# A change to a kernel

A Trainium2 kernel in raw Bass. Each change is traced through the code before it is run; then its result is given, and at the end why.

## The inputs

From the reference program:

~~~python
D_MODEL = 2048
BATCH = 1
SEQ = 256
DEPTH = 1
MLA_HEADS = 8
MLA_Q_RANK = 512
MLA_KV_RANK = 256
MLA_NOPE_DIM = 128
MLA_ROPE_DIM = 64
MLA_V_DIM = 128
MLA_QK_DIM = MLA_NOPE_DIM + MLA_ROPE_DIM
MLA_Q_BLOCK = 128
MOBA_HEADS = 8
MOBA_HEAD_DIM = 128
MOBA_BLOCK = 256
MOBA_TOPK = 3
MOBA_Q_CHUNK = 32
MLA_WIDTH = MLA_HEADS * MLA_V_DIM
MOBA_WIDTH = MOBA_HEADS * MOBA_HEAD_DIM
MIX_WIDTH = MLA_WIDTH + MOBA_WIDTH
IN_SPLITS = (MLA_Q_RANK, MLA_KV_RANK, MLA_ROPE_DIM, MOBA_WIDTH, MOBA_WIDTH, MOBA_WIDTH)
IN_PROJ_DIM = sum(IN_SPLITS)
FFN_DIM = 5632
ROPE_THETA = 10000.0
NORM_EPS = 1e-6
NEG_INF = -1e30
kernel_name = "hymba_mla_moba_macaron_block"
_drawn_inputs = setup_inputs
def setup_inputs(seed: int = 0) -> dict:
    key = jax.random.key(seed)
    ks = jax.random.split(key, 24)
    def w(k, fan_in, fan_out):
        return jax.random.normal(k, (DEPTH, fan_in, fan_out), jnp.float32) * fan_in ** -0.5
    def g(k, n):
        return 1.0 + 0.02 * jax.random.normal(k, (DEPTH, n), jnp.float32)
    return {
        "x": jax.random.normal(ks[0], (BATCH, SEQ, D_MODEL), jnp.float32),
        "ffn1_pre_g": g(ks[1], D_MODEL),
        "ffn1_w_gate": w(ks[2], D_MODEL, FFN_DIM),
        "ffn1_w_up": w(ks[3], D_MODEL, FFN_DIM),
        "ffn1_w_down": w(ks[4], FFN_DIM, D_MODEL),
        "ffn1_post_g": g(ks[5], D_MODEL),
        "mix_pre_g": g(ks[6], D_MODEL),
        "w_in": w(ks[7], D_MODEL, IN_PROJ_DIM),
        "mla_q_norm_g": g(ks[8], MLA_Q_RANK),
        "mla_kv_norm_g": g(ks[9], MLA_KV_RANK),
        "mla_w_uq": w(ks[10], MLA_Q_RANK, MLA_HEADS * MLA_QK_DIM),
        "mla_w_ukv": w(ks[11], MLA_KV_RANK, MLA_HEADS * (MLA_NOPE_DIM + MLA_V_DIM)),
        "mla_out_g": g(ks[12], MLA_WIDTH),
        "moba_out_g": g(ks[13], MOBA_WIDTH),
        "w_out": w(ks[14], MIX_WIDTH, D_MODEL),
        "mix_post_g": g(ks[15], D_MODEL),
        "ffn2_pre_g": g(ks[16], D_MODEL),
        "ffn2_w_gate": w(ks[17], D_MODEL, FFN_DIM),
        "ffn2_w_up": w(ks[18], D_MODEL, FFN_DIM),
        "ffn2_w_down": w(ks[19], FFN_DIM, D_MODEL),
        "ffn2_post_g": g(ks[20], D_MODEL),
    }
def setup_inputs(seed=0):
    import zlib
    import numpy as np
    out = dict(_drawn_inputs(seed))
    spreads = {}
    factors = {'ffn1_pre_g': 3.056,
     'ffn1_post_g': 4.423,
     'mla_q_norm_g': 6.387,
     'mla_kv_norm_g': 4.056,
     'mla_out_g': 22.667,
     'moba_out_g': 21.73,
     'mix_post_g': 10.629,
     'ffn2_pre_g': 19.875,
     'ffn2_post_g': 35.069}
    for name, (base, spread) in spreads.items():
        noise = np.random.default_rng([zlib.crc32(name.encode()), seed]).standard_normal(out[name].shape)
        drawn = base * np.exp(spread * noise) if base else spread * noise
        out[name] = __import__('jax').numpy.asarray(drawn.astype(out[name].dtype))
    for name, factor in factors.items():
        out[name] = (out[name] * factor).astype(out[name].dtype)
    return out
~~~

## The kernel

This version passes the check below. Parts that the changes do not touch are left out, as marked.

~~~python
from collections import namedtuple
from contextlib import ExitStack
import numpy as np
import concourse.bass as bass
from concourse import mybir
P = 128
TILES = 2
TOKENS = P * TILES
D = 2048
DC = D // P
FFN = 5632
FB = 256
N_FB = FFN // FB
FC = FFN // P
HEADS = 8
HD = 128
ROPE = 64
Q_RANK, KV_RANK = 512, 256
QC, KVC = Q_RANK // P, KV_RANK // P
BANK = 512
RAW = 4
PIECE = 2048
WARM = 20
ALIGN_PAD = 1920
EPS = 1e-6
MASKED = -1e30
MOBA_SCALE = float(HD) ** -0.5
MLA_SCALE = float(HD + ROPE) ** -0.5
IN_BLOCKS, UQ_BLOCKS, UKV_BLOCKS, OUT_BLOCKS = 8, 4, 4, 4
LAT = KV_RANK + ROPE
UQ_WIDTH = 2 * (HD + ROPE)
GU1 = 0
DOWN1 = GU1 + 4 * N_FB
IN = DOWN1 + FC
UQ = IN + 4 * IN_BLOCKS
UKV = UQ + UQ_BLOCKS
OUT = UKV + UKV_BLOCKS
GU2 = OUT + 4 * OUT_BLOCKS
DOWN2 = GU2 + 4 * N_FB
PIECES = DOWN2 + FC
HALF = FC // 2
B_GU1 = 0
B_IN = B_GU1 + N_FB
B_UQ = B_IN + IN_BLOCKS
B_UKV = B_UQ + UQ_BLOCKS
B_OUT = B_UKV + UKV_BLOCKS
B_GU2 = B_OUT
T_GU1 = 0
T_CQ = T_GU1 + N_FB
T_CKV = T_CQ + 1
T_QK = T_CKV + 1
T_UQ = T_QK + 4
T_UKV = T_UQ + UQ_BLOCKS
T_GU2 = T_UKV + UKV_BLOCKS
K_GU1 = T_GU1
K_QK, K_UQ, K_UKV, K_GU2 = T_QK - 1, T_UQ - 1, T_UKV - 1, T_GU2 - 1
G_Q, G_KV = 4 * DC, 4 * DC + QC
G_ROWS = 4 * DC + QC + KVC
VAR_STEPS, LAST_SUMS = 2 * (1 + 2 + 1 + 1 + 1 + 1 + 1 + OUT_BLOCKS + 1 + 1), 28
MOBA_TAB, MLA_TAB = 3 * HD // 2, 3 * ROPE // 2
(R_PRE1, R_POST1, R_PRE_MIX, R_Q, R_KV, R_MOBA, R_MLA, R_POST_MIX, R_PRE2, R_POST2) = range(10)
ALU = mybir.AluOpType
ACT = mybir.ActivationFunctionType
F32 = mybir.dt.float32
F32R = mybir.dt.float32r
BF16 = mybir.dt.bfloat16
Piece = namedtuple("Piece", "index slot fills split")
def piece(first, i=0, step=0):
    return Piece(first + step * i, first % RAW, first // RAW + (step // RAW) * i, first % 2)
def build_layer(nc, x, xT_in, stream, gains, post_gains, rope, out):
    ctx = ExitStack()
    with ctx:
        def sb(name, shape, dt=F32, stack=ctx):
            return stack.enter_context(nc.sbuf_tensor(name, shape, dt))
        def sem(name):
            return ctx.enter_context(nc.semaphore(name))
        sb("align_pad", [P, ALIGN_PAD // 4])
        rows = sb("rows", [P, TILES, D])
        raw = sb("raw", [P, RAW, PIECE])
        w_hi = sb("w_hi", [P, 2, PIECE], F32R)
        w_lo = sb("w_lo", [P, 2, PIECE], F32R)
        with ExitStack() as s:
            act_hi = sb("act_hi", [P, DC, TOKENS], F32R, s)
            act_lo = sb("act_lo", [P, DC, TOKENS], F32R, s)
# ... lines 85 to 102 left out
            silu = sb("silu", [P, TILES, FB], F32, s)
            hid = sb("hid", [P, TILES, FB], F32, s)
        with ExitStack() as s:
            sb("junk_at", [P, 2, 2, 2, TOKENS], F32, s)
            junk = sb("junk", [P, D], BF16, s)
        lat_hi = sb("lat_hi", [P, QC + KVC, TOKENS], F32R)
        lat_lo = sb("lat_lo", [P, QC + KVC, TOKENS], F32R)
        with ExitStack() as s:
            xT = sb("xT", [P, DC, TOKENS], F32, s)
        with ExitStack() as s:
            scaled = sb("scaled", [P, TILES, D], F32, s)
        with ExitStack() as s:
            lat = sb("lat", [P, TILES, Q_RANK + KV_RANK + ROPE], F32, s)
# ... lines 116 to 119 left out
        rot_a = sb("rot_a", [P, BANK])
        rot_b = sb("rot_b", [P, BANK])
        tab_r = sb("tab_r", [P, TILES, MOBA_TAB])
        gain_row = sb("gain_row", [P, D])
        ident = sb("ident", [P, P])
        mask = sb("mask", [P, 2 * P])
        gain = sb("gain", [P, G_ROWS])
# ... lines 127 to 130 left out
        rs = sb("rs", [P, 10, TILES])
        minus_half = sb("minus_half", [P, TILES])
        peak = sb("peak", [P, 2, TILES])
        shift = sb("shift", [P, 2, TILES])
        total = sb("total", [P, 2, TILES])
        rtotal = sb("rtotal", [P, 2, TILES])
        junk_mix = probs[:, 0, 0:256].bitcast(BF16)
        banks = ctx.enter_context(nc.psum_tensor("banks", [P, 8, BANK], F32))
        xT_landed = [sem(f"xT_landed{k}") for k in range(4)]
        rows_landed = [sem(f"rows_landed{t}") for t in range(TILES)]
        gains_landed = sem("gains_landed")
        tab_landed = sem("tab_landed")
        gain_row_landed = sem("gain_row_landed")
        raw_landed = [sem(f"raw_landed{s}") for s in range(RAW)]
# ... lines 145 to 148 left out
        hi_ready = sem("hi_ready")
        lo_ready = sem("lo_ready")
        hid_hi_ready = sem("hid_hi_ready")
        piece_used = sem("piece_used")
# ... lines 153 to 160 left out
        silu_ready = sem("silu_ready")
        taken = sem("taken")
        turned = sem("turned")
        kept = sem("kept")
# ... lines 165 to 169 left out
        first_landed = sem("first_landed")
        chunk_hi_ready = sem("chunk_hi_ready")
        chunk_lo_ready = sem("chunk_lo_ready")
        y_scaled = sem("y_scaled")
        last_bank_done = sem("last_bank_done")
        last_hid_ready = sem("last_hid_ready")
        last_hi_ready = sem("last_hi_ready")
# ... lines 177 to 190 left out
        def cut(t, slot, chunks, width):
            return t[:, slot, 0:chunks * width].rearrange("p (c n) -> p c n", c=chunks)
        def result(block, t):
            return banks[:, 2 * (block % 2) + t, :]
        def tile_of(t):
            return slice(t * P, (t + 1) * P)
        def quarter(k):
            return slice(k * BANK, (k + 1) * BANK)
        def down_banks(half, t):
            return ((6, 0), (2, 4))[half][t]
# ... lines 201 to 206 left out
            return act_hi[:, c, :], act_lo[:, c, :]
        def turned_chunk(turn, c):
            return xT[:, c, :] if turn == 0 else turn_at(turn, c // 4, c % 4)
        def rs_of(job, t=TILES - 1):
            return TILES * job + t + 1
        block = ctx.enter_context(nc.Block())
        @block.sync
        def _(sp):
# ... lines 215 to 217 left out
            def load(pc, width=PIECE):
                raw_free(pc)
                sp.dma_start(raw[:, pc.slot, 0:width], stream[bass.ds(pc.index, 1), :, 0:width]
                             .rearrange("o p n -> (o p) n")).then_inc(raw_landed[pc.slot], 16)
            def load_from(first, end):
                with sp.Fori(0, (end - first) // RAW) as i:
                    for n in range(RAW):
                        load(piece(first + n, i, RAW))
            def load_gain_row(n, uses):
                sp.wait_ge(y_scaled, uses)
                sp.dma_start(gain_row[:, :], post_gains[n, :].partition_broadcast(P)).then_inc(gain_row_landed, 16)
            sp.dma_start(raw[:, 0, 0:PIECE // 2], stream[0, :, 0:PIECE // 2]).then_inc(first_landed, 16)
# ... lines 230 to 235 left out
            for n in range(RAW, 2 * RAW):
                load(piece(n))
                if n - RAW < TILES:
                    sp.dma_start(rows[:, n - RAW, :], x_dram[:, n - RAW, :]).then_inc(rows_landed[n - RAW], 16)
            sp.dma_start(gain_row[:, :], post_gains[0, :].partition_broadcast(P)).then_inc(gain_row_landed, 16)
            sp.dma_start(tab[:, :, :], rope.rearrange("(t p) n -> p t n", p=P)).then_inc(tab_landed, 16)
            load_from(2 * RAW, IN + 4)
            for n in range(4, 8):
                load(piece(IN + n), 4 * LAT)
            load_from(IN + 8, IN + 12)
# ... lines 246 to 248 left out
                load(piece(UQ + n), QC * UQ_WIDTH)
            for n in range(UKV_BLOCKS):
                load(piece(UKV + n), KVC * BANK)
            load_from(OUT, GU2 + 4)
            load_gain_row(2, 4 + 2 * OUT_BLOCKS)
            load_from(GU2 + 4, PIECES)
            for t in range(TILES):
                for k in range(4):
                    sp.wait_ge(rows_ready, 24 + 4 * t + k + 1)
# ... lines 258 to 306 left out
        def _(act):
# ... lines 308 to 329 left out
            def gate(stage, b, parity):
                first, job = (B_GU1, R_PRE1) if stage == GU1 else (B_GU2, R_PRE2)
                if not (isinstance(b, int) and b == 0):
                    act.wait_ge(taken, 2 * first + 2 * b)
                for t in range(TILES):
                    nc.scalar.activation(silu[:, t, :], result(parity, t)[:, 0:FB], ACT.Silu,
                                         scale=rs[:, job, t:t + 1]).then_inc(silu_ready, 1)
            def keep_hidden(stage, b):
                first = T_GU1 if stage == GU1 else T_GU2
                act.wait_ge(turned, first + b + 1)
                nc.scalar.copy(hidT[:, bass.ds(2 * b, 2), :],
                               banks[:, 4, :].rearrange("p (c n) -> p c n", c=2)).then_inc(kept, 1)
            def gate_up(stage, turn):
# ... lines 343 to 380 left out
                gate(stage, 0, 0)
                take_high(piece(stage + 6))
                take_high(piece(stage + 7))
                keep_hidden(stage, 0)
                with act.Fori(0, (N_FB - 2) // 2) as n:
                    for e in range(2):
                        for i in range(4):
                            take_high(piece(stage + 8 + 4 * e + i, n, 8))
                            if i == 1:
                                gate(stage, 2 * n + (e + 1), (e + 1) % 2)
                        keep_hidden(stage, 2 * n + (e + 1))
            def take_high_down(pc, n):
                act.wait_ge(raw_landed[pc.slot], 16 * (pc.fills + 1))
                act.wait_ge(piece_used, pc.index - 1)
                nc.scalar.activation(w_hi[:, pc.split, :], raw[:, pc.slot, :], ACT.Copy).then_inc(hi_ready, 1)
                nc.scalar.copy(hid_split[:, pc.split, 0], hidT[:, bass.ds(2 * n, 2), :]).then_inc(hid_hi_ready, 1)
# ... lines 397 to 417 left out
            def down(gu_stage, stage):
                take_high_down(piece(stage), 0)
                take_high_down(piece(stage + 1), 1)
                gate(gu_stage, N_FB - 1, 1)
                keep_hidden(gu_stage, N_FB - 1)
                with act.Fori(0, (HALF - 2) // 4) as i:
                    for n in range(2, 6):
                        take_high_down(piece(stage + n, i, 4), 4 * i + n)
# ... lines 426 to 598 left out
        def _(dve):
            def take_low(pc, width=PIECE):
                dve.wait_ge(hi_ready, pc.index + 1)
                nc.vector.tensor_tensor(w_lo[:, pc.split, 0:width], raw[:, pc.slot, 0:width],
                                        w_hi[:, pc.split, 0:width], ALU.subtract).then_inc(lo_ready, 1)
# ... lines 604 to 613 left out
            def multiply_hidden(stage, b, parity):
# ... lines 615 to 617 left out
                for t in range(TILES):
                    dve.wait_ge(silu_ready, b * 2 + (2 * before + t + 1))
                    nc.vector.scalar_tensor_tensor(
                        out=hid[:, t, :], in0=result(parity, t)[:, FB:], scalar=rs[:, job, t:t + 1],
                        in1=silu[:, t, :], op0=ALU.mult, op1=ALU.mult).then_inc(taken, 1)
            def add_residual(job, turn, scale_last, following=None):
                def add(k, t):
                    if k == 0:
                        scale_last(t)
# ... lines 627 to 673 left out
            def gate_up(stage):
                take_low(piece(stage + 4))
                take_low(piece(stage + 5))
                dve.wait_ge(rs_ready, rs_of(R_PRE1 if stage == GU1 else R_PRE2))
                multiply_hidden(stage, 0, 0)
                take_low(piece(stage + 6))
                take_low(piece(stage + 7))
                with dve.Fori(0, (N_FB - 2) // 2) as n:
                    for e in range(2):
                        for i in range(4):
                            take_low(piece(stage + 8 + 4 * e + i, n, 8))
                            if i == 1:
                                multiply_hidden(stage, 2 * n + (e + 1), (e + 1) % 2)
            def take_low_down(pc, n, hid_base):
                dve.wait_ge(hi_ready, pc.index + 1)
                nc.vector.tensor_tensor(w_lo[:, pc.split, :], raw[:, pc.slot, :], w_hi[:, pc.split, :],
# ... lines 690 to 699 left out
            def down(gu_stage, stage, sums_before, gain_loads):
                base = DOWN1 if stage == DOWN1 else DOWN2 - FC
                take_low_down(piece(stage), 0, base)
                take_low_down(piece(stage + 1), 1, base)
                multiply_hidden(gu_stage, N_FB - 1, 1)
                with dve.Fori(0, (HALF - 2) // 4) as i:
                    for n in range(2, 6):
                        take_low_down(piece(stage + n, i, 4), 4 * i + n, base)
# ... lines 708 to 980 left out
        def _(pe):
            def three_passes(out_ap, hi, lo, rhs_hi, rhs_lo, start, stop, chain=False):
                nc.tensor.matmul(out_ap, hi, rhs_hi, start=start, stop=False, skip_group_check=chain)
                nc.tensor.matmul(out_ap, hi, rhs_lo, start=False, stop=False, skip_group_check=chain)
                return nc.tensor.matmul(out_ap, lo, rhs_hi, start=False, stop=stop, skip_group_check=chain)
# ... lines 986 to 1033 left out
                    turn(n_turn, 3)
                dense_piece(piece(at + 2), 2, blk, 0, BANK, n_turn)
                dense_piece(piece(at + 3), 3, blk, 0, BANK, n_turn)
            def turn_hidden(stage, b):
                blocks, keeps = ((B_GU1, K_GU1) if stage == GU1 else (B_GU2, K_GU2))
                if not (isinstance(b, int) and b == 0):
                    pe.wait_ge(kept, keeps + b)
                pe.wait_ge(taken, b * 2 + (2 * blocks + 2))
                for c in range(2):
                    for t in range(TILES):
# ... lines 1044 to 1046 left out
            def gate_up(stage, n_turn):
# ... lines 1048 to 1050 left out
                    dense_piece(piece(stage + 4 + i), i, blocks + 1, 1)
                    if i == 1:
                        turn_hidden(stage, 0)
                with pe.Fori(0, (N_FB - 2) // 2) as n:
                    for e in range(2):
                        for i in range(4):
                            dense_piece(piece(stage + 8 + 4 * e + i, n, 8), i, n * 2 + (blocks + 2 + e), e)
                            if i == 1:
                                turn_hidden(stage, n * 2 + (1 + e))
            def down_piece(pc, half, first=False):
                pe.wait_ge(lo_ready, pc.index + 1)
                rhs_hi, rhs_lo = cut(w_hi, pc.split, 2, D // 2), cut(w_lo, pc.split, 2, D // 2)
                for t in range(TILES):
                    b = down_banks(half, t)
                    for j in range(2):
                        hi = hid_split[:, pc.split, 0, j, tile_of(t)]
                        lo = hid_split[:, pc.split, 1, j, tile_of(t)]
                        for lhs, rhs in ((hi, rhs_hi), (hi, rhs_lo), (lo, rhs_hi)):
# ... lines 1069 to 1071 left out
                    mm.then_inc(piece_used if t else tile0_done, 1)
            def down(gu_stage, stage):
                blocks, keeps = ((B_GU1, K_GU1) if gu_stage == GU1 else (B_GU2, K_GU2))
                pe.wait_ge(taken, 2 * blocks + 2 * (N_FB - 1))
                down_piece(piece(stage), 0, True)
                turn_hidden(gu_stage, N_FB - 1)
                down_piece(piece(stage + 1), 0)
                with pe.Fori(0, (HALF - 2) // 4) as i:
                    for n in range(2, 6):
                        down_piece(piece(stage + n, i, 4), 0)
# ... lines 1082 to 1303 left out
    parts = []
# ... lines 1305 to 1308 left out
    return np.concatenate(parts, axis=1).astype(np.float32)
def lay_out_weights(w):
    stream = np.zeros((PIECES, P, PIECE), np.float32)
    def put(first, a):
        groups, cols, chunks, _, width = a.shape
        a = a.transpose(1, 0, 3, 2, 4).reshape(cols * groups, P, chunks * width)
        stream[first:first + cols * groups, :, 0:chunks * width] = a
    def cut_up(m, chunks, width):
        rows, cols = m.shape
        return m.reshape(rows // (chunks * P), chunks, P, cols // width, width).transpose(0, 3, 1, 2, 4)
    for n, gu, dn in ((1, GU1, DOWN1), (2, GU2, DOWN2)):
        gate, up = (cut_up(w[f"ffn{n}_w_{k}"][0], 4, FB) for k in ("gate", "up"))
        put(gu, np.concatenate([gate, up], axis=4))
        put(dn, cut_up(w[f"ffn{n}_w_down"][0], 2, D // 2))
    w_in = w["w_in"][0]
    rest = Q_RANK + LAT
    put(IN, cut_up(w_in[:, 0:Q_RANK], 4, BANK))
    put(IN + 4, cut_up(w_in[:, Q_RANK:rest], 4, LAT))
# ... lines 1327 to 1332 left out
def kernel(**inputs):
# ... lines 1334 to 1344 left out
        "post_gains": np.concatenate([w["ffn1_post_g"], w["mix_post_g"], w["ffn2_post_g"]]),
        "rope": rope_tables(),
    }
    nc = bacc.Bacc("TRN2", target_bir_lowering=False, num_devices=1)
    args = [nc.dram_tensor(f"in_{n}", a.shape, F32, kind="ExternalInput").ap() for n, a in arrays.items()]
    args.append(nc.dram_tensor("out_rows", (1, TOKENS, D), F32, kind="ExternalOutput").ap())
    build_layer(nc, *args)
    ins = {f"in_{n}": a for n, a in arrays.items()}
    return run_bass_kernel_spmd(nc, [ins], core_ids=[0]).results[0]["out_rows"]
~~~

## The check

Each version is built for the chip and then run in the instruction-level simulator with its race detector on. The run must end, and the outputs must be finite and agree with the reference within bounds. A version can fail by a data race, a semaphore race, a deadlock, NaN or inf, wrong values, a read of memory that it has not written, or a refusal by the build. The simulator fills memory that was never written with NaN and refuses most reads of bytes that still belong to an earlier tile. The race detector takes semaphore waits and drains, with what follows from them, as order. Queue order serves between TensorE's matmuls and transposes, except in the row-tile case below; on another engine it does not order a compute instruction's write after an earlier compute instruction's read, whatever the distance. It also counts as data races, when nothing orders them, two engines on one PSUM bank and 32-partition quadrant, reads included; two matmuls from different row tiles of one tiling mode into one bank and quadrant; and two Pool instructions in which different Q7 cores both read or both write the same 16 partitions, the cores being counted from each operand's start partition. A wait on an engine's compute instruction covers its earlier compute instructions. Most reads of SBUF or PSUM bytes last written under another tensor's name are refused, padding included.

## Change 1, to the kernel above

~~~diff
--- before.py
+++ after.py
@@ -21,7 +21,12 @@
 RAW = 4
 PIECE = 2048
 WARM = 20
+SCRATCH = 8192
 ALIGN_PAD = 1920
+UNITS = N_FB // 2
+PAIRS = 2
+W_CHUNKS = 2 * PAIRS
+OPERAND = PAIRS * BANK
 EPS = 1e-6
 MASKED = -1e30
 MOBA_SCALE = float(HD) ** -0.5
@@ -65,8 +70,29 @@
 F32R = mybir.dt.float32r
 BF16 = mybir.dt.bfloat16
 Piece = namedtuple("Piece", "index slot fills split")
+SLOT_SHIFT = (-(UNITS - 1), -(UNITS - 1), UNITS - 1, UNITS - 1)
+def fills_before(first, slot):
+    return first // RAW + SLOT_SHIFT[slot] * ((first >= DOWN1) + (first >= DOWN2))
 def piece(first, i=0, step=0):
-    return Piece(first + step * i, first % RAW, first // RAW + (step // RAW) * i, first % 2)
+    slot = first % RAW
+    return Piece(first + step * i, slot, fills_before(first, slot) + (step // RAW) * i, first % 2)
+L1, L2, L3, SUM4, L4, OP4, L5, L6 = range(8)
+UNIT_SLOT = {L1: 2, L2: 3, L3: 2, L4: 3, L5: 2, L6: 3}
+UNIT_FILL = {L1: 0, L2: 0, L3: 1, L4: 1, L5: 2, L6: 2}
+UNIT_FREE = {L1: -1, L2: 0, L3: 1, L4: 2, L5: 3, L6: 5}
+LOAD_SLOTS = (2, 3, 2, 0, 3, 1, 2, 3)
+def unit_piece(stage, u, k):
+    slot = UNIT_SLOT[k]
+    return Piece(u * 8 + (stage + k), slot, u * 3 + (fills_before(stage, slot) + 2 - 3 + UNIT_FILL[k]), slot % 2)
+def unit_fills(stage, u, slot):
+    return u + (fills_before(stage, slot) + 2 - 1)
+O_P1, O_P3, O_P7, O_P6, O_P5, O_P2, O_P4 = range(7)
+OP_SLOT = {O_P1: 0, O_P3: 1, O_P7: 0, O_P6: 1, O_P5: 0, O_P2: 1, O_P4: 0}
+A11, A21, A12, A22, S1, S2, S3, S4 = range(8)
+OP_ACT = {O_P1: A11, O_P2: A12, O_P3: S4, O_P4: A22, O_P5: S1, O_P6: S2, O_P7: S3}
+X_BANK, Y_BANK, Z_BANK = 5, 6, 7
+OP_BANK = {O_P1: X_BANK, O_P6: X_BANK, O_P5: X_BANK, O_P3: Y_BANK, O_P2: Y_BANK, O_P7: Z_BANK, O_P4: Z_BANK}
+OP_RAW = {O_P1: (0, 0), O_P3: (1, 1), O_P7: (1, 1), O_P6: (0, 0), O_P5: (0, 1), O_P2: (1, 0), O_P4: (1, 0)}
 def build_layer(nc, x, xT_in, stream, gains, post_gains, rope, out):
     ctx = ExitStack()
     with ctx:
@@ -75,6 +101,7 @@
         def sem(name):
             return ctx.enter_context(nc.semaphore(name))
         sb("align_pad", [P, ALIGN_PAD // 4])
+        op_lo = sb("op_lo", [P, 2, OPERAND], F32R)
         rows = sb("rows", [P, TILES, D])
         raw = sb("raw", [P, RAW, PIECE])
         w_hi = sb("w_hi", [P, 2, PIECE], F32R)
@@ -103,12 +130,20 @@
             silu = sb("silu", [P, TILES, FB], F32, s)
             hid = sb("hid", [P, TILES, FB], F32, s)
         with ExitStack() as s:
+            normed = sb("normed", [P, PAIRS, 8, P], F32, s)
+        with ExitStack() as s:
+            sb("part_at", [P, 2, BANK], F32, s)
+            part1 = sb("part1", [P, TILES, BANK], F32, s)
+        with ExitStack() as s:
             sb("junk_at", [P, 2, 2, 2, TOKENS], F32, s)
             junk = sb("junk", [P, D], BF16, s)
         lat_hi = sb("lat_hi", [P, QC + KVC, TOKENS], F32R)
         lat_lo = sb("lat_lo", [P, QC + KVC, TOKENS], F32R)
         with ExitStack() as s:
             xT = sb("xT", [P, DC, TOKENS], F32, s)
+        with ExitStack() as s:
+            pair_hi = sb("pair_hi", [P, PAIRS, 8, P], F32R, s)
+            pair_lo = sb("pair_lo", [P, PAIRS, 8, P], F32R, s)
         with ExitStack() as s:
             scaled = sb("scaled", [P, TILES, D], F32, s)
         with ExitStack() as s:
@@ -120,6 +155,8 @@
         rot_a = sb("rot_a", [P, BANK])
         rot_b = sb("rot_b", [P, BANK])
         tab_r = sb("tab_r", [P, TILES, MOBA_TAB])
+        with ExitStack() as s:
+            op_hi = sb("op_hi", [P, 2, OPERAND], F32R, s)
         gain_row = sb("gain_row", [P, D])
         ident = sb("ident", [P, P])
         mask = sb("mask", [P, 2 * P])
@@ -134,6 +171,8 @@
         shift = sb("shift", [P, 2, TILES])
         total = sb("total", [P, 2, TILES])
         rtotal = sb("rtotal", [P, 2, TILES])
+        part0 = sb("part0", [P, TILES, BANK])
+        rs_rows = part0[:, 0, 0:TOKENS].rearrange("p (t n) -> p t n", t=TILES)
         junk_mix = probs[:, 0, 0:256].bitcast(BF16)
         banks = ctx.enter_context(nc.psum_tensor("banks", [P, 8, BANK], F32))
         xT_landed = [sem(f"xT_landed{k}") for k in range(4)]
@@ -170,6 +209,18 @@
         first_landed = sem("first_landed")
         chunk_hi_ready = sem("chunk_hi_ready")
         chunk_lo_ready = sem("chunk_lo_ready")
+        op_hi_ready = sem("op_hi_ready")
+        op_lo_ready = sem("op_lo_ready")
+        op_used = sem("op_used")
+        sum_ready = sem("sum_ready")
+        part_kept = sem("part_kept")
+        parts_joined = sem("parts_joined")
+        block_mixed = sem("block_mixed")
+        rs_spread = sem("rs_spread")
+        rs_turned = sem("rs_turned")
+        norm_step = sem("norm_step")
+        pair_hi_ready = sem("pair_hi_ready")
+        pair_ready = sem("pair_ready")
         y_scaled = sem("y_scaled")
         last_bank_done = sem("last_bank_done")
         last_hid_ready = sem("last_hid_ready")
@@ -207,6 +258,13 @@
             return act_hi[:, c, :], act_lo[:, c, :]
         def turned_chunk(turn, c):
             return xT[:, c, :] if turn == 0 else turn_at(turn, c // 4, c % 4)
+        def op_raw(op):
+            slot, half = OP_RAW[op]
+            return raw[:, slot, half * OPERAND:(half + 1) * OPERAND]
+        def ffn(stage):
+            return 0 if stage == GU1 else 1
+        def per_unit(stage, u, count, n):
+            return u * count + (ffn(stage) * count * (UNITS - 1) - count + n)
         def rs_of(job, t=TILES - 1):
             return TILES * job + t + 1
         block = ctx.enter_context(nc.Block())
@@ -223,6 +281,16 @@
                 with sp.Fori(0, (end - first) // RAW) as i:
                     for n in range(RAW):
                         load(piece(first + n, i, RAW))
+            def load_units(stage):
+                for n in range(4):
+                    load(piece(stage + 8 + n))
+                with sp.Fori(0, UNITS - 1) as i:
+                    for n in range(8):
+                        at = i * 8 + (stage + 12 + n)
+                        load(Piece(at, LOAD_SLOTS[n], 0, 0))
+            def load_row_late(n, stage):
+                sp.wait_ge(piece_used, stage)
+                sp.dma_start(gain_row[:, :], post_gains[n, :].partition_broadcast(P)).then_inc(gain_row_landed, 16)
             def load_gain_row(n, uses):
                 sp.wait_ge(y_scaled, uses)
                 sp.dma_start(gain_row[:, :], post_gains[n, :].partition_broadcast(P)).then_inc(gain_row_landed, 16)
@@ -237,9 +305,11 @@
                 load(piece(n))
                 if n - RAW < TILES:
                     sp.dma_start(rows[:, n - RAW, :], x_dram[:, n - RAW, :]).then_inc(rows_landed[n - RAW], 16)
-            sp.dma_start(gain_row[:, :], post_gains[0, :].partition_broadcast(P)).then_inc(gain_row_landed, 16)
             sp.dma_start(tab[:, :, :], rope.rearrange("(t p) n -> p t n", p=P)).then_inc(tab_landed, 16)
-            load_from(2 * RAW, IN + 4)
+            load_units(GU1)
+            load_from(DOWN1 + 4, DOWN1 + 12)
+            load_row_late(0, DOWN1)
+            load_from(DOWN1 + 12, IN + 4)
             for n in range(4, 8):
                 load(piece(IN + n), 4 * LAT)
             load_from(IN + 8, IN + 12)
@@ -249,9 +319,11 @@
                 load(piece(UQ + n), QC * UQ_WIDTH)
             for n in range(UKV_BLOCKS):
                 load(piece(UKV + n), KVC * BANK)
-            load_from(OUT, GU2 + 4)
-            load_gain_row(2, 4 + 2 * OUT_BLOCKS)
-            load_from(GU2 + 4, PIECES)
+            load_from(OUT, GU2 + 8)
+            load_units(GU2)
+            load_from(DOWN2 + 4, DOWN2 + 12)
+            load_row_late(2, DOWN2)
+            load_from(DOWN2 + 12, PIECES)
             for t in range(TILES):
                 for k in range(4):
                     sp.wait_ge(rows_ready, 24 + 4 * t + k + 1)
@@ -334,9 +406,76 @@
                 for t in range(TILES):
                     nc.scalar.activation(silu[:, t, :], result(parity, t)[:, 0:FB], ACT.Silu,
                                          scale=rs[:, job, t:t + 1]).then_inc(silu_ready, 1)
-            def keep_hidden(stage, b):
+            def take_high_in(stage, u, k):
+                pc = unit_piece(stage, u, k)
+                act.wait_ge(raw_landed[pc.slot], 16 * (pc.fills + 1))
+                act.wait_ge(piece_used, u * 8 + (stage + UNIT_FREE[k]))
+                nc.scalar.activation(w_hi[:, pc.split, :], raw[:, pc.slot, :], ACT.Copy).then_inc(hi_ready, 1)
+            def operand_high(stage, u, op):
+                later = not (isinstance(u, int) and u == 1)
+                if op == O_P1:
+                    act.wait_ge(raw_landed[0], 16 * (unit_fills(stage, u, 0) + 1))
+                    if later:
+                        act.wait_ge(piece_used, u * 8 + (stage - 8 + OP4 + 1))
+                elif op == O_P3:
+                    act.wait_ge(raw_landed[1], 16 * (unit_fills(stage, u, 1) + 1))
+                    if later:
+                        act.wait_ge(piece_used, u * 8 + (stage - 8 + SUM4 + 1))
+                elif op == O_P7:
+                    act.wait_ge(sum_ready, per_unit(stage, u, 3, 1))
+                    act.wait_ge(op_used, per_unit(stage, u, 5, 1))
+                elif op == O_P6:
+                    act.wait_ge(sum_ready, per_unit(stage, u, 3, 3))
+                    act.wait_ge(op_used, per_unit(stage, u, 5, 2))
+                elif op == O_P5:
+                    act.wait_ge(sum_ready, per_unit(stage, u, 3, 2))
+                    act.wait_ge(op_used, per_unit(stage, u, 5, 3))
+                elif op == O_P2:
+                    act.wait_ge(op_used, per_unit(stage, u, 5, 4))
+                else:
+                    act.wait_ge(lo_ready, u * 8 + (stage + SUM4 + 1))
+                    act.wait_ge(op_used, per_unit(stage, u, 5, 5))
+                nc.scalar.activation(op_hi[:, OP_SLOT[op], :], op_raw(op), ACT.Copy)\
+                  .then_inc(hi_ready if op in (O_P2, O_P4) else op_hi_ready, 1)
+            def keep_part(stage, u, to, bank, used, n):
+                if n == 0 and not (isinstance(u, int) and u == 1):
+                    act.wait_ge(taken, u * 4 + 2 * (B_GU1 if stage == GU1 else B_GU2))
+                act.wait_ge(op_used, per_unit(stage, u, 5, used + 1))
+                nc.scalar.copy(to, banks[:, bank, :]).then_inc(part_kept, 1)
+            def gate_mixed(stage, order, part, mixes):
+                act.wait_ge(taken, order * 2 + 2 * (B_GU1 if stage == GU1 else B_GU2))
+                for t in range(TILES):
+                    act.wait_ge(block_mixed, mixes + t)
+                    nc.scalar.activation(silu[:, t, :], part[:, t, 0:FB], ACT.Silu).then_inc(silu_ready, 1)
+            def unit(stage, u, last=False):
+                if isinstance(u, int) and u == 1:
+                    gate(stage, 1, 1)
+                else:
+                    gate_mixed(stage, u * 2 - 1, part0, per_unit(stage, u - 1, 4, 3))
+                operand_high(stage, u, O_P7)
+                keep_part(stage, u, part0[:, 0, :], X_BANK, O_P1, 0)
+                operand_high(stage, u, O_P6)
+                take_high_in(stage, u, L2)
+                keep_hidden(stage, 1 if isinstance(u, int) and u == 1 else u * 2 - 2, u * 2 - 1)
+                keep_part(stage, u, part1[:, 1, :], Z_BANK, O_P7, 1)
+                operand_high(stage, u, O_P5)
+                keep_part(stage, u, part0[:, 1, :], X_BANK, O_P6, 2)
+                take_high_in(stage, u, L3)
+                operand_high(stage, u, O_P2)
+                keep_part(stage, u, part1[:, 0, :], X_BANK, O_P5, 3)
+                take_high_in(stage, u, L4)
+                operand_high(stage, u, O_P4)
+                take_high_in(stage, u, L5)
+                gate_mixed(stage, u * 2, part1, per_unit(stage, u, 4, 1))
+                take_high_in(stage, u, L6)
+                keep_hidden(stage, u * 2 + 1, u * 2)
+                if not last:
+                    operand_high(stage, u + 1, O_P1)
+                    operand_high(stage, u + 1, O_P3)
+                    take_high_in(stage, u + 1, L1)
+            def keep_hidden(stage, b, order):
                 first = T_GU1 if stage == GU1 else T_GU2
-                act.wait_ge(turned, first + b + 1)
+                act.wait_ge(turned, order + (first + 1))
                 nc.scalar.copy(hidT[:, bass.ds(2 * b, 2), :],
                                banks[:, 4, :].rearrange("p (c n) -> p c n", c=2)).then_inc(kept, 1)
             def gate_up(stage, turn):
@@ -381,14 +520,16 @@
                 gate(stage, 0, 0)
                 take_high(piece(stage + 6))
                 take_high(piece(stage + 7))
-                keep_hidden(stage, 0)
-                with act.Fori(0, (N_FB - 2) // 2) as n:
-                    for e in range(2):
-                        for i in range(4):
-                            take_high(piece(stage + 8 + 4 * e + i, n, 8))
-                            if i == 1:
-                                gate(stage, 2 * n + (e + 1), (e + 1) % 2)
-                        keep_hidden(stage, 2 * n + (e + 1))
+                keep_hidden(stage, 0, 0)
+                act.wait_ge(norm_step, 5 * ffn(stage) + 5)
+                nc.scalar.copy(pair_hi[:, :, :, :], normed[:, :, :, :]).then_inc(pair_hi_ready, 1)
+                operand_high(stage, 1, O_P1)
+                operand_high(stage, 1, O_P3)
+                take_high_in(stage, 1, L1)
+                unit(stage, 1)
+                with act.Fori(0, UNITS - 3) as n:
+                    unit(stage, n + 2)
+                unit(stage, UNITS - 1, True)
             def take_high_down(pc, n):
                 act.wait_ge(raw_landed[pc.slot], 16 * (pc.fills + 1))
                 act.wait_ge(piece_used, pc.index - 1)
@@ -418,8 +559,8 @@
             def down(gu_stage, stage):
                 take_high_down(piece(stage), 0)
                 take_high_down(piece(stage + 1), 1)
-                gate(gu_stage, N_FB - 1, 1)
-                keep_hidden(gu_stage, N_FB - 1)
+                gate_mixed(gu_stage, N_FB - 1, part0, per_unit(gu_stage, UNITS - 1, 4, 3))
+                keep_hidden(gu_stage, N_FB - 2, N_FB - 1)
                 with act.Fori(0, (HALF - 2) // 4) as i:
                     for n in range(2, 6):
                         take_high_down(piece(stage + n, i, 4), 4 * i + n)
@@ -620,6 +761,109 @@
                     nc.vector.scalar_tensor_tensor(
                         out=hid[:, t, :], in0=result(parity, t)[:, FB:], scalar=rs[:, job, t:t + 1],
                         in1=silu[:, t, :], op0=ALU.mult, op1=ALU.mult).then_inc(taken, 1)
+            def take_low_in(stage, u, k):
+                pc = unit_piece(stage, u, k)
+                dve.wait_ge(hi_ready, pc.index + 1)
+                nc.vector.tensor_tensor(w_lo[:, pc.split, :], raw[:, pc.slot, :], w_hi[:, pc.split, :], ALU.subtract)\
+                  .then_inc(lo_ready, 1)
+            def operand_low(stage, u, op):
+                if op == O_P2:
+                    dve.wait_ge(hi_ready, u * 8 + (stage + SUM4 + 1))
+                elif op == O_P4:
+                    dve.wait_ge(hi_ready, u * 8 + (stage + OP4 + 1))
+                else:
+                    dve.wait_ge(op_hi_ready, per_unit(stage, u, 5, op + 1))
+                slot = OP_SLOT[op]
+                nc.vector.tensor_tensor(op_lo[:, slot, :], op_raw(op), op_hi[:, slot, :], ALU.subtract)\
+                  .then_inc(lo_ready if op == O_P4 else op_lo_ready, 1)
+            def first_sums(stage, u):
+                nc.vector.tensor_tensor(op_raw(O_P7), op_raw(O_P3), op_raw(O_P5), ALU.subtract).then_inc(sum_ready, 1)
+                nc.vector.tensor_tensor(op_raw(O_P5), op_raw(O_P5), op_raw(O_P1), ALU.subtract).then_inc(sum_ready, 1)
+                dve.wait_ge(sum_ready, per_unit(stage, u, 3, 2))
+                nc.vector.tensor_tensor(op_raw(O_P6), op_raw(O_P1), op_raw(O_P7), ALU.add).then_inc(sum_ready, 1)
+            def last_sum(stage, u):
+                dve.wait_ge(sum_ready, per_unit(stage, u, 3, 3))
+                nc.vector.tensor_tensor(op_raw(O_P4), op_raw(O_P2), op_raw(O_P6), ALU.subtract).then_inc(lo_ready, 1)
+            def join_part(part, t, other):
+                nc.vector.tensor_tensor(part[:, t, :], part[:, t, :], other, ALU.add).then_inc(parts_joined, 1)
+            def mix_block(stage, u, part, bank, used, joined):
+                job = R_PRE1 if stage == GU1 else R_PRE2
+                dve.wait_ge(piece_used, u * 8 + (stage + used + 1))
+                dve.wait_ge(parts_joined, per_unit(stage, u, 4, joined))
+                for t in range(TILES):
+                    nc.vector.scalar_tensor_tensor(
+                        out=part[:, t, :], in0=banks[:, bank + t, :], scalar=rs[:, job, t:t + 1],
+                        in1=part[:, t, :], op0=ALU.mult, op1=ALU.add).then_inc(block_mixed, 1)
+            def multiply_mixed(stage, order, part, mixes):
+                turns, before = (T_GU1, 0) if stage == GU1 else (T_GU2, N_FB)
+                dve.wait_ge(turned, order + turns)
+                for t in range(TILES):
+                    dve.wait_ge(block_mixed, mixes + t)
+                    dve.wait_ge(silu_ready, order * 2 + (2 * before + t + 1))
+                    nc.vector.tensor_tensor(hid[:, t, :], part[:, t, FB:], silu[:, t, :], ALU.mult).then_inc(taken, 1)
+            def unit(stage, u, last=False):
+                if isinstance(u, int) and u == 1:
+                    multiply_hidden(stage, 1, 1)
+                else:
+                    mix_block(stage, u - 1, part0, 0, L6, 4)
+                    multiply_mixed(stage, u * 2 - 1, part0, per_unit(stage, u - 1, 4, 3))
+                operand_low(stage, u, O_P7)
+                operand_low(stage, u, O_P6)
+                take_low_in(stage, u, L2)
+                operand_low(stage, u, O_P5)
+                take_low_in(stage, u, L3)
+                operand_low(stage, u, O_P2)
+                last_sum(stage, u)
+                dve.wait_ge(part_kept, per_unit(stage, u, 4, 4))
+                join_part(part1, 1, part1[:, 0, :])
+                dve.wait_ge(op_used, per_unit(stage, u, 5, O_P3 + 1))
+                join_part(part1, 0, banks[:, Y_BANK, :])
+                take_low_in(stage, u, L4)
+                operand_low(stage, u, O_P4)
+                mix_block(stage, u, part1, 2, L3, 2)
+                dve.wait_ge(piece_used, u * 8 + (stage + SUM4 + 1))
+                join_part(part0, 0, banks[:, Y_BANK, :])
+                multiply_mixed(stage, u * 2, part1, per_unit(stage, u, 4, 1))
+                take_low_in(stage, u, L5)
+                take_low_in(stage, u, L6)
+                dve.wait_ge(piece_used, u * 8 + (stage + OP4 + 1))
+                join_part(part0, 1, banks[:, Z_BANK, :])
+                if not last:
+                    operand_low(stage, u + 1, O_P1)
+                    operand_low(stage, u + 1, O_P3)
+                    first_sums(stage, u + 1)
+                    take_low_in(stage, u + 1, L1)
+            def spread_rs(stage):
+                job = R_PRE1 if stage == GU1 else R_PRE2
+                for t in range(TILES):
+                    ins = nc.vector.tensor_scalar(rs_rows[:, t, :], ident[:, :], 0.0, rs[:, job, t:t + 1],
+                                                  ALU.mult, ALU.add)
+                ins.then_inc(rs_spread, 1)
+                first = act_hi[:, 0:W_CHUNKS, :].rearrange("p (a k) n -> p a (k n)", a=PAIRS)
+                rest = act_lo[:, 0:W_CHUNKS, :].rearrange("p (a k) n -> p a (k n)", a=PAIRS)
+                to = normed[:, :, 0:4, :].rearrange("p a o n -> p a (o n)")
+                nc.vector.tensor_tensor(to, first, rest, ALU.add).then_inc(norm_step, 1)
+            def norm_pairs(stage):
+                def at(op):
+                    return normed[:, :, op, :]
+                dve.wait_ge(rs_turned, ffn(stage) + 1)
+                dve.wait_ge(norm_step, 5 * ffn(stage) + 1)
+                for a in range(PAIRS):
+                    both = normed[:, a, 0:4, :].rearrange("p (k t) n -> p k (t n)", k=2)
+                    row = banks[:, X_BANK, 0:TOKENS].unsqueeze(1).to_broadcast([P, 2, TOKENS])
+                    ins = nc.vector.tensor_tensor(both, both, row, ALU.mult)
+                ins.then_inc(norm_step, 1)
+                dve.wait_ge(norm_step, 5 * ffn(stage) + 2)
+                nc.vector.tensor_tensor(at(S3), at(A11), at(A21), ALU.subtract)
+                nc.vector.tensor_tensor(at(S1), at(A21), at(A22), ALU.add).then_inc(norm_step, 1)
+                dve.wait_ge(norm_step, 5 * ffn(stage) + 3)
+                nc.vector.tensor_tensor(at(S2), at(S1), at(A11), ALU.subtract).then_inc(norm_step, 1)
+                dve.wait_ge(norm_step, 5 * ffn(stage) + 4)
+                nc.vector.tensor_tensor(at(S4), at(A12), at(S2), ALU.subtract).then_inc(norm_step, 1)
+            def split_pairs(stage):
+                dve.wait_ge(pair_hi_ready, ffn(stage) + 1)
+                nc.vector.tensor_tensor(pair_lo[:, :, :, :], normed[:, :, :, :], pair_hi[:, :, :, :], ALU.subtract)\
+                  .then_inc(pair_ready, 1)
             def add_residual(job, turn, scale_last, following=None):
                 def add(k, t):
                     if k == 0:
@@ -676,14 +920,19 @@
                 take_low(piece(stage + 5))
                 dve.wait_ge(rs_ready, rs_of(R_PRE1 if stage == GU1 else R_PRE2))
                 multiply_hidden(stage, 0, 0)
+                spread_rs(stage)
                 take_low(piece(stage + 6))
+                norm_pairs(stage)
                 take_low(piece(stage + 7))
-                with dve.Fori(0, (N_FB - 2) // 2) as n:
-                    for e in range(2):
-                        for i in range(4):
-                            take_low(piece(stage + 8 + 4 * e + i, n, 8))
-                            if i == 1:
-                                multiply_hidden(stage, 2 * n + (e + 1), (e + 1) % 2)
+                split_pairs(stage)
+                operand_low(stage, 1, O_P1)
+                operand_low(stage, 1, O_P3)
+                first_sums(stage, 1)
+                take_low_in(stage, 1, L1)
+                unit(stage, 1)
+                with dve.Fori(0, UNITS - 3) as n:
+                    unit(stage, n + 2)
+                unit(stage, UNITS - 1, True)
             def take_low_down(pc, n, hid_base):
                 dve.wait_ge(hi_ready, pc.index + 1)
                 nc.vector.tensor_tensor(w_lo[:, pc.split, :], raw[:, pc.slot, :], w_hi[:, pc.split, :],
@@ -700,8 +949,9 @@
             def down(gu_stage, stage, sums_before, gain_loads):
                 base = DOWN1 if stage == DOWN1 else DOWN2 - FC
                 take_low_down(piece(stage), 0, base)
+                mix_block(gu_stage, UNITS - 1, part0, 0, L6, 4)
                 take_low_down(piece(stage + 1), 1, base)
-                multiply_hidden(gu_stage, N_FB - 1, 1)
+                multiply_mixed(gu_stage, N_FB - 1, part0, per_unit(gu_stage, UNITS - 1, 4, 3))
                 with dve.Fori(0, (HALF - 2) // 4) as i:
                     for n in range(2, 6):
                         take_low_down(piece(stage + n, i, 4), 4 * i + n, base)
@@ -1034,10 +1284,80 @@
                     turn(n_turn, 3)
                 dense_piece(piece(at + 2), 2, blk, 0, BANK, n_turn)
                 dense_piece(piece(at + 3), 3, blk, 0, BANK, n_turn)
+            def unit_dense(stage, u, k):
+                pc = unit_piece(stage, u, k)
+                first = isinstance(u, int) and u == 1
+                blocks = B_GU1 if stage == GU1 else B_GU2
+                bank, i = (2, k + 1) if k <= L3 else (0, (L4, L5, L6).index(k) + 1)
+                pe.wait_ge(lo_ready, pc.index + 1)
+                if k == L1 and first:
+                    pe.wait_ge(taken, 2 * blocks + 4)
+                elif k == L1:
+                    pe.wait_ge(block_mixed, per_unit(stage, u - 1, 4, 2))
+                elif k == L4 and not first:
+                    pe.wait_ge(block_mixed, per_unit(stage, u - 1, 4, 4))
+                rhs_hi, rhs_lo = cut(w_hi, pc.split, 4, BANK), cut(w_lo, pc.split, 4, BANK)
+                for j in range(4):
+                    c = 4 * i + j
+                    for t in range(TILES):
+                        mm = three_passes(banks[:, bank + t, :], act_hi[:, c, tile_of(t)], act_lo[:, c, tile_of(t)],
+                                          rhs_hi[:, j, :], rhs_lo[:, j, :], start=(c == W_CHUNKS), stop=(c == DC - 1))
+                mm.then_inc(piece_used, 1)
+            def product(stage, u, op):
+                first = isinstance(u, int) and u == 1
+                if op == O_P4:
+                    pe.wait_ge(lo_ready, u * 8 + (stage + OP4 + 1))
+                else:
+                    pe.wait_ge(op_lo_ready, per_unit(stage, u, 6, op + 1))
+                if op == O_P1 and first:
+                    pe.wait_ge(pair_ready, ffn(stage) + 1)
+                elif op == O_P1:
+                    pe.wait_ge(part_kept, per_unit(stage, u - 1, 4, 4))
+                elif op == O_P3 and not first:
+                    pe.wait_ge(parts_joined, per_unit(stage, u - 1, 4, 3))
+                elif op == O_P7 and not first:
+                    pe.wait_ge(parts_joined, per_unit(stage, u - 1, 4, 4))
+                elif op == O_P6:
+                    pe.wait_ge(part_kept, per_unit(stage, u, 4, 1))
+                elif op == O_P5:
+                    pe.wait_ge(part_kept, per_unit(stage, u, 4, 3))
+                elif op == O_P2:
+                    pe.wait_ge(parts_joined, per_unit(stage, u, 4, 2))
+                elif op == O_P4:
+                    pe.wait_ge(part_kept, per_unit(stage, u, 4, 2))
+                slot, a = OP_SLOT[op], OP_ACT[op]
+                fresh = op in (O_P1, O_P3, O_P2, O_P7)
+                for n in range(PAIRS):
+                    mm = three_passes(banks[:, OP_BANK[op], :], pair_hi[:, n, a, :], pair_lo[:, n, a, :],
+                                      op_hi[:, slot, quarter(n)], op_lo[:, slot, quarter(n)],
+                                      start=fresh and n == 0, stop=n == PAIRS - 1, chain=True)
+                mm.then_inc(piece_used if op in (O_P2, O_P4) else op_used, 1)
+            def unit(stage, u):
+                product(stage, u, O_P1)
+                product(stage, u, O_P3)
+                unit_dense(stage, u, L1)
+                turn_hidden(stage, u * 2 - 1)
+                product(stage, u, O_P7)
+                product(stage, u, O_P6)
+                unit_dense(stage, u, L2)
+                product(stage, u, O_P5)
+                unit_dense(stage, u, L3)
+                product(stage, u, O_P2)
+                unit_dense(stage, u, L4)
+                turn_hidden(stage, u * 2)
+                product(stage, u, O_P4)
+                unit_dense(stage, u, L5)
+                unit_dense(stage, u, L6)
+            def turn_rs(stage):
+                pe.wait_ge(rs_spread, ffn(stage) + 1)
+                for t in range(TILES):
+                    mm = nc.tensor.matmul(banks[:, X_BANK, tile_of(t)], rs_rows[:, t, :], ident[:, :],
+                                          start=True, stop=True)
+                mm.then_inc(rs_turned, 1)
             def turn_hidden(stage, b):
                 blocks, keeps = ((B_GU1, K_GU1) if stage == GU1 else (B_GU2, K_GU2))
                 if not (isinstance(b, int) and b == 0):
-                    pe.wait_ge(kept, keeps + b)
+                    pe.wait_ge(kept, b + keeps)
                 pe.wait_ge(taken, b * 2 + (2 * blocks + 2))
                 for c in range(2):
                     for t in range(TILES):
@@ -1051,17 +1371,18 @@
                     dense_piece(piece(stage + 4 + i), i, blocks + 1, 1)
                     if i == 1:
                         turn_hidden(stage, 0)
-                with pe.Fori(0, (N_FB - 2) // 2) as n:
-                    for e in range(2):
-                        for i in range(4):
-                            dense_piece(piece(stage + 8 + 4 * e + i, n, 8), i, n * 2 + (blocks + 2 + e), e)
-                            if i == 1:
-                                turn_hidden(stage, n * 2 + (1 + e))
-            def down_piece(pc, half, first=False):
+                        turn_rs(stage)
+                unit(stage, 1)
+                with pe.Fori(0, UNITS - 3) as n:
+                    unit(stage, n + 2)
+                unit(stage, UNITS - 1)
+            def down_piece(pc, half, first=False, mixes=None):
                 pe.wait_ge(lo_ready, pc.index + 1)
                 rhs_hi, rhs_lo = cut(w_hi, pc.split, 2, D // 2), cut(w_lo, pc.split, 2, D // 2)
                 for t in range(TILES):
                     b = down_banks(half, t)
+                    if t and mixes is not None:
+                        pe.wait_ge(block_mixed, mixes)
                     for j in range(2):
                         hi = hid_split[:, pc.split, 0, j, tile_of(t)]
                         lo = hid_split[:, pc.split, 1, j, tile_of(t)]
@@ -1072,10 +1393,10 @@
                     mm.then_inc(piece_used if t else tile0_done, 1)
             def down(gu_stage, stage):
                 blocks, keeps = ((B_GU1, K_GU1) if gu_stage == GU1 else (B_GU2, K_GU2))
-                pe.wait_ge(taken, 2 * blocks + 2 * (N_FB - 1))
-                down_piece(piece(stage), 0, True)
+                pe.wait_ge(parts_joined, per_unit(gu_stage, UNITS - 1, 4, 4))
+                down_piece(piece(stage), 0, True, per_unit(gu_stage, UNITS - 1, 4, 4))
+                down_piece(piece(stage + 1), 0)
                 turn_hidden(gu_stage, N_FB - 1)
-                down_piece(piece(stage + 1), 0)
                 with pe.Fori(0, (HALF - 2) // 4) as i:
                     for n in range(2, 6):
                         down_piece(piece(stage + n, i, 4), 0)
@@ -1318,8 +1639,27 @@
         return m.reshape(rows // (chunks * P), chunks, P, cols // width, width).transpose(0, 3, 1, 2, 4)
     for n, gu, dn in ((1, GU1, DOWN1), (2, GU2, DOWN2)):
         gate, up = (cut_up(w[f"ffn{n}_w_{k}"][0], 4, FB) for k in ("gate", "up"))
-        put(gu, np.concatenate([gate, up], axis=4))
+        both = np.concatenate([gate, up], axis=4)
+        put(gu, both[:, 0:2])
         put(dn, cut_up(w[f"ffn{n}_w_down"][0], 2, D // 2))
+        first = stream[dn:dn + 4].copy()
+        blocks = both.transpose(1, 0, 2, 3, 4).reshape(N_FB, DC, P, BANK)
+        def side_by_side(parts):
+            return np.concatenate(parts, axis=1)
+        def plain(b, i):
+            return side_by_side([blocks[b, 4 * i + j] for j in range(4)])
+        def paired(u, k):
+            return side_by_side([blocks[2 * u + e, 2 * a + k] for e in range(2) for a in range(PAIRS)])
+        def loaded_ahead(u):
+            if u < UNITS:
+                return paired(u, 0), paired(u, 1), plain(2 * u + 1, 1), plain(2 * u + 1, 2)
+            return tuple(first)
+        stream[gu + 8:gu + 12] = loaded_ahead(1)
+        for u in range(1, UNITS):
+            first_w, second_w, first_l, second_l = loaded_ahead(u + 1)
+            stream[gu + 4 + 8 * u:gu + 12 + 8 * u] = (
+                plain(2 * u + 1, 3), plain(2 * u, 1), plain(2 * u, 2), first_w, plain(2 * u, 3), second_w,
+                first_l, second_l)
     w_in = w["w_in"][0]
     rest = Q_RANK + LAT
     put(IN, cut_up(w_in[:, 0:Q_RANK], 4, BANK))
@@ -1345,7 +1685,7 @@
         "post_gains": np.concatenate([w["ffn1_post_g"], w["mix_post_g"], w["ffn2_post_g"]]),
         "rope": rope_tables(),
     }
-    nc = bacc.Bacc("TRN2", target_bir_lowering=False, num_devices=1)
+    nc = bacc.Bacc("TRN2", target_bir_lowering=False, num_devices=1, dynamic_dma_scratch_size=SCRATCH)
     args = [nc.dram_tensor(f"in_{n}", a.shape, F32, kind="ExternalInput").ap() for n, a in arrays.items()]
     args.append(nc.dram_tensor("out_rows", (1, TOKENS, D), F32, kind="ExternalOutput").ap())
     build_layer(nc, *args)
~~~

### Trace

1. Hunks in order.
- Constants and helpers: `SCRATCH`, `UNITS`=11, `fills_before`, `unit_piece`, and maps from product to raw half, operand slot and bank (5, 6, 7).
- SBUF: `op_lo` (8 KiB), `normed`, `part1`, `pair_hi/lo`, `op_hi`, `part0` (4 KiB) with view `rs_rows`.
- Twelve semaphores, among them `op_hi_ready`, `op_lo_ready`, `op_used`, `sum_ready`, `part_kept`, `parts_joined`, `block_mixed`.
- SP: `load_units`, `load_row_late`; the early `gain_row` loads are moved.
- ACT: `operand_high`, `keep_part`, `gate_mixed`, `unit`; `keep_hidden` takes an order.
- DVE: `operand_low`, `first_sums`, `last_sum`, joins, `mix_block`, `spread_rs`, `norm_pairs`, `unit`.
- PE: `unit_dense`, `product`, `unit`, `turn_rs`; `down_piece` gets a wait on `block_mixed`.
- Host: the stream order of each gate/up stage; DMA scratch set to 8192.

2. Slots and fills. GU1 is 0 and DOWN1 is 88. The unit loads use slots `(2, 3, 2, 0, 3, 1, 2, 3)`: three each for slots 2 and 3, one each for 0 and 1. Plain numbering gives two each, so over 10 units slots 2 and 3 gain 10 fills and slots 0 and 1 lose 10. `SLOT_SHIFT` is (-10, -10, 10, 10). For u=1, L1 is piece 8, slot 2, fill 8+(0+2-3+0)-5: written out, `u * 3 + (0 + 2 - 3 + 0)` = 2, which matches piece 10 loaded third into slot 2 (the "8-5" was a slip). L2 is slot 3, fill 2. For u=2, L1 has fill 5. For u=10, L5 has fill 30-1+2 = 31, and `piece(90)` has fill 22+10 = 32. The counts close. `raw_free` is partly left out and is not guessed at.

3. Host order. Pieces 8 to 11 hold `paired(1,0)`, `paired(1,1)`, `plain(3,1)`, `plain(3,2)`. L1 and L2 therefore carry odd block chunks 4 to 11, and `plain(3,3)` comes first in the following eight, for L3. Banks 2 and 3 take the odd block, and `bank, i = (2, k + 1)` gives i=1,2,3. The even block goes to banks 0 and 1. Raw slot 0 is [W11 | W12] and slot 1 is [W21 | W22], where each first half is the even block. This agrees.

4. Progress counts. PE increments `op_used` for P1, P3, P7, P6, P5: five per unit, 1 to 5 at u=1 and 6 to 10 at u=2. `op_lo_ready` rises six times (P1, P3, P7, P6, P5, P2), matching `per_unit(..., 6, op + 1)`. `hi_ready` rises L1, L2, L3, P2, L4, P4, L5, L6, which matches indices 0 to 7. `lo_ready` has `last_sum` at 3 and P4 at 5. `parts_joined` runs part1/1, part1/0, part0/0, part0/1; `part_kept` is four; `block_mixed` is four.

5. Can the waits cycle at u=1? PE P2 needs `parts_joined` 2. DVE reaches it after `part_kept` 4, which ACT gives after `op_used` 5, and PE gives that at P5, before P2. The high and low halves of P2 precede those steps. P4 needs `lo_ready` 14; ACT needs `lo_ready` 12 from `last_sum`. `turn_hidden(2)` needs `taken` 6, for which DVE needs `piece_used` 12 (P2), already issued. At u=10 the next-unit prefetch is skipped, and `down` waits on `parts_joined` 40, which DVE reaches before its own down pieces. No cycle appears in the printed lines.

6. Shared bytes. `op_hi` (8 KiB) lies where `gain_row` follows. `load_row_late` waits `piece_used` ≥ 88, after every product has read `op_hi`; its ACT writer and DVE reader precede those products by semaphores. `normed` is last read by `split_pairs`, and P1 waits `pair_ready` before `op_used` lets `keep_part` write `part1`. The enclosing lines of the older tensors are left out, so their exact placement is not settled.

7. PSUM. `turn_rs` writes two disjoint column ranges of bank 5 with `start=True` each; per the Trainium skill's PSUM page, `first_mm` clears bits, not data, so the first range stays. DVE reads it after `rs_turned`, and P1 overwrites after `pair_ready`. Between P1, P6 and P5, PE waits `part_kept` 1 and 3 before touching bank 5 again. P2 waits `parts_joined` 2 before rewriting bank 6. Each DVE instruction names at most one PSUM tensor input. These accesses are ordered.

8. Raw halves on DVE, entering unit 1. The issue order is:
`operand_low(stage, 1, O_P1)`, `operand_low(stage, 1, O_P3)`, `first_sums(stage, 1)`.
`operand_low` for P3 is `tensor_tensor(op_lo[:, slot, :], op_raw(op), op_hi[:, slot, :], ...)` and reads raw slot 1, elements 1024 to 2047. The next instruction is `tensor_tensor(op_raw(O_P7), op_raw(O_P3), op_raw(O_P5), ALU.subtract)`. `OP_RAW` gives P7 and P3 both (1, 1), so it writes the bytes just read. Does a wait stand between them? The only earlier wait is `op_hi_ready` ≥ 2, ACT's increment. ACT's P3 copy waits `raw_landed[1]` and nothing from DVE, so it covers ACT's read but says nothing of DVE's P3 subtraction. `op_lo_ready` is waited on only by PE. The write after read has queue order alone.

9. Does anything else supply that order? The check states that outside TensorE queue order does not order a write after an earlier read, and only waits and explicit drains count. The Trainium skill's VectorE page says the per-operation DRAIN is a start-to-start gap, not a data-visibility fence. No explicit drain is printed here. The in-place read inside the first sum belongs to one instruction and is harmless, but the previous instruction's read remains.

10. The second line in `first_sums` repeats the pattern: it writes `op_raw(O_P5)` = (0, 1), which the first sum read as its second input. The `sum_ready` wait for 2 comes only after both are issued. The third sum writes (0, 0), read by `operand_low` P1 and by the second sum. The wait for `sum_ready` 2 covers both, since a wait on an engine's compute instruction covers its earlier compute instructions. That third sum closes, which shows what the first two lack.

11. `last_sum` writes `op_raw(O_P4)` = (1, 0) right after `operand_low(stage, u, O_P2)` reads (1, 0). Its wait is `sum_ready` 3, reached by an instruction before that subtraction, so this is open too. Likewise `join_part(part1, 1, part1[:, 0, :])` reads `part1[:, 0, :]` and the next join writes it. Between them is only `op_used` ≥ 2, met long before. These recur in all 10 units of both stages.

12. Space and build. Persistent growth is `op_lo` 8192 bytes plus `part0` 4096 bytes; the scratch argument returns some. The left-out allocations prevent a total. All new elementwise operands are legal for their engines, and `op_hi`, `pair_hi` and the rest are written under their own names before their reads.

13. Forecast. The slot, fill and counter arithmetic holds, so neither a hang nor wrong values is indicated. The earliest certain fault is at entry to unit 1 of the first feed-forward: the P3 low subtraction reads raw slot 1's second half and the P7 sum overwrites it with no wait between. The (0, 1) half, the (1, 0) half and `part1[:, 0, :]` follow. The forecast is a data race.

Verdict before the run: it fails with a data race (chance of passing: 14 in 100).

### Result

The version failed with a data race.

~~~text
PsumBankConflict: PSUM bank conflict (core 0): PE WRITE(banks) and the earlier Activation READ(banks) both use PSUM bank 2, partitions 0-31, and nothing orders them: the earlier instruction is Activation instruction #39 and engine PE is only synchronized with Activation instructions through #33.
Prior Instruction I-783 : ACT Activation wait:S[taken]>=2 out=[dt.float32@silu_set:[[512, 128], [1, 256]]] in=[dt.float32@banks_set+1024:[[4096, 128], [1, 256]], 0, dt.float32@rs_set:[[20, 128], [1, 1]], 0] func=ActivationFunctionType.Silu  update:S[silu_ready]++1
Current Instruction I-4267 :  PE Matmult wait:S[lo_ready]>=8 out=[dt.float32@banks_set+1024:[[4096, 128], [1, 512]]] in=[dt.float32r@w_hi_set+2048:[[4096, 128], [1, 512]], dt.float32r@act_hi_set+3072:[[4096, 128], [1, 128]]] start_tensor_calc=False stop_tensor_calc=False tile_size=(128, 128) tile_position=(0, 0) 
~~~

## Trying a fix

The PE write waits `lo_ready` 8 and reads activation chunk 12 (offset 3072/256): it opens piece 7, the last of block 1, in bank 2. ACT #39 is the t=0 Silu of `gate(stage, 1, 1)`, whose `taken` 2 proves only block 0 consumed. Before the change, that gate followed the high split of piece 9, which waited `piece_used` 8. Now `unit(stage, 1)` follows L1, whose `UNIT_FREE` of -1 gives 7: piece 6 done. The gate must wait `piece_used` `stage + 8`; there, it also orders DVE through `silu_ready`, without delaying L1. Later units read dense banks behind `mix_block`'s own wait. Separately, steps 8, 10 and 11 name unordered DVE overwrites in `first_sums`, `last_sum` and the second `part1` join; these receive waits too.

~~~diff
--- before.py
+++ after.py
@@ -450,4 +450,5 @@
             def unit(stage, u, last=False):
                 if isinstance(u, int) and u == 1:
+                    act.wait_ge(piece_used, stage + 8)
                     gate(stage, 1, 1)
                 else:
@@ -778,5 +779,7 @@
                   .then_inc(lo_ready if op == O_P4 else op_lo_ready, 1)
             def first_sums(stage, u):
+                dve.wait_ge(op_lo_ready, per_unit(stage, u, 6, O_P3 + 1))
                 nc.vector.tensor_tensor(op_raw(O_P7), op_raw(O_P3), op_raw(O_P5), ALU.subtract).then_inc(sum_ready, 1)
+                dve.wait_ge(sum_ready, per_unit(stage, u, 3, 1))
                 nc.vector.tensor_tensor(op_raw(O_P5), op_raw(O_P5), op_raw(O_P1), ALU.subtract).then_inc(sum_ready, 1)
                 dve.wait_ge(sum_ready, per_unit(stage, u, 3, 2))
@@ -784,4 +787,5 @@
             def last_sum(stage, u):
                 dve.wait_ge(sum_ready, per_unit(stage, u, 3, 3))
+                dve.wait_ge(op_lo_ready, per_unit(stage, u, 6, O_P2 + 1))
                 nc.vector.tensor_tensor(op_raw(O_P4), op_raw(O_P2), op_raw(O_P6), ALU.subtract).then_inc(lo_ready, 1)
             def join_part(part, t, other):
@@ -818,4 +822,5 @@
                 join_part(part1, 1, part1[:, 0, :])
                 dve.wait_ge(op_used, per_unit(stage, u, 5, O_P3 + 1))
+                dve.wait_ge(parts_joined, per_unit(stage, u, 4, 1))
                 join_part(part1, 0, banks[:, Y_BANK, :])
                 take_low_in(stage, u, L4)
~~~

Piece 7 depends on ACT's and DVE's splits of that piece, both issued before the new gate wait, so no cycle is indicated. The four DVE waits count increments DVE itself has already issued: `op_lo_ready` 2 and 6 of six, `sum_ready` 1 of three, `parts_joined` 1 of four. No storage or increment changes. The remaining risk lies in left-out lines, chiefly `raw_free` and the aliased allocations, and in a later fault the first stop hid. Chance of passing: 74 in 100.

The patched version passed the check.

The pass confirms that the gate's wait cures the reported fault. The four DVE waits add order that this fault did not need and were not tested alone. The change stays whole. In the cause, "which waited `piece_used` 8" rests on a left-out line of `take_high` and is only likely. The patched version was not run on a chip.

## Why change 1 failed

The deciding rule is the check's: two engines may not touch one PSUM bank and quadrant unordered, reads included. A chip could be harmed too: if the accesses meet in time, the Trainium skill's PSUM page gives `PSUM_COLLISION`, status 1004 and mostly wrong read data. Even if they do not meet, SiLU takes an incomplete sum when its read comes before piece 7's matmuls.

The trace in hindsight. The forecast of a data race came true by a wrong cause. The trace never followed the wait of `gate(stage, 1, 1)`; step 7 treated banks 5 and 6 only.

Step 13 is false where it gives the P3 low subtraction and the P7 sum as "The earliest certain fault": the run stopped on ACT and PE on a dense bank. Its "neither a hang nor wrong values is indicated" is false as to values: the gate could read bank 2 before piece 7 was added. Neither run shows the check objecting to the DVE pairs of steps 8, 10 and 11, since the first stopped elsewhere and the patched version puts waits between them. By the check's printed rule on a write after an earlier read they are unordered, but no run shows a stop on one.

The counts of steps 2, 4 and 5 recompute correctly, and the pass supports their finding of no hang. Step 12 left the space open; the patched version built.

To carry over. When the instructions ahead of a kept one are moved or replaced, as in a peeled loop, recompute which completion count the kept one, here a PSUM reader, now inherits from the waits ahead of it. Here the `piece_used` count before the gate was 7, while its block ended at 8.
